# A change to a kernel

A Trainium2 kernel in raw Bass. Each change is traced through the code before it is run; then its result is given, and at the end why.

## The inputs

From the reference program:

~~~python
D_MODEL = 1024
BATCH = 1
SEQ = 512
DEPTH = 2
EPS = 1e-6
ROPE_BASE = 10000.0
MASK_VALUE = -1e30
LOG_FLOOR = 1e-20
HG_HEADS = 4
HG_DK = 128
HG_DV = 128
HG_WIDTH = HG_HEADS * HG_DV
HG_CHUNK = 64
MLA_HEADS = 8
MLA_D_NOPE = 64
MLA_D_ROPE = 32
MLA_D_V = 64
MLA_D_C = 256
MLA_D_CQ = 768
MLA_WIDTH = MLA_HEADS * MLA_D_V
MLA_Q_BLOCK = 128
RET_HEADS = 4
RET_DK = 64
RET_DV = 128
RET_WIDTH = RET_HEADS * RET_DV
RET_CHUNK = 128
IN_SIZES = (
    HG_HEADS * HG_DK, HG_HEADS * HG_DK, HG_WIDTH, HG_WIDTH,
    MLA_D_CQ, MLA_D_C, MLA_D_ROPE, MLA_WIDTH,
    RET_HEADS * RET_DK, RET_HEADS * RET_DK, RET_WIDTH, RET_WIDTH,
    D_MODEL, D_MODEL, D_MODEL,
)
D_IN = sum(IN_SIZES)
kernel_name = "hybrid_hgrn2_mla_retention_block"
_drawn_inputs = setup_inputs
def setup_inputs(seed: int = 0) -> dict:
    key = jax.random.key(seed)
    ks = jax.random.split(key, 20)
    f32 = jnp.float32
    def nrm(k, shape, fan_in):
        return jax.random.normal(k, shape, f32) * (fan_in ** -0.5)
    def gain(k, shape):
        return 1.0 + 0.01 * jax.random.normal(k, shape, f32)
    return {
        "x": jax.random.normal(ks[0], (BATCH, SEQ, D_MODEL), f32),
        "c": jax.random.normal(ks[1], (BATCH, D_MODEL), f32),
        "positions": jnp.broadcast_to(jnp.arange(SEQ, dtype=jnp.int32), (BATCH, SEQ)),
        "norm_g": gain(ks[2], (DEPTH, D_MODEL)),
        "w_mod": 0.5 * nrm(ks[3], (DEPTH, D_MODEL, 3 * D_MODEL), D_MODEL),
        "b_mod": 0.01 * jax.random.normal(ks[4], (DEPTH, 3 * D_MODEL), f32),
        "w_in": nrm(ks[5], (DEPTH, D_MODEL, D_IN), D_MODEL),
        "hg_lb_logits": 0.5 * jax.random.normal(ks[6], (DEPTH, HG_HEADS * HG_DK), f32),
        "hg_onorm_g": gain(ks[7], (DEPTH, HG_DV)),
        "mla_g_cq": gain(ks[8], (DEPTH, MLA_D_CQ)),
        "mla_w_uq": nrm(ks[9], (DEPTH, MLA_D_CQ, MLA_HEADS * (MLA_D_NOPE + MLA_D_ROPE)), MLA_D_CQ),
        "mla_g_ckv": gain(ks[10], (DEPTH, MLA_D_C)),
        "mla_w_ukv": nrm(ks[11], (DEPTH, MLA_D_C, MLA_HEADS * (MLA_D_NOPE + MLA_D_V)), MLA_D_C),
        "w_pa": nrm(ks[12], (DEPTH, HG_WIDTH, D_MODEL), HG_WIDTH),
        "w_pb": nrm(ks[13], (DEPTH, MLA_WIDTH, D_MODEL), MLA_WIDTH),
        "w_pc": nrm(ks[14], (DEPTH, RET_WIDTH, D_MODEL), RET_WIDTH),
        "w_out": nrm(ks[15], (DEPTH, D_MODEL, D_MODEL), D_MODEL),
        "final_g": gain(ks[16], (D_MODEL,)),
    }
def setup_inputs(seed=0):
    import zlib
    import numpy as np
    out = dict(_drawn_inputs(seed))
    spreads = {}
    factors = {'norm_g': 8.0,
     'b_mod': 5.592,
     'hg_lb_logits': 8.0,
     'hg_onorm_g': 8.0,
     'mla_g_cq': 8.0,
     'mla_w_uq': 2.892,
     'mla_g_ckv': 8.0,
     'final_g': 5.726}
    for name, (base, spread) in spreads.items():
        noise = np.random.default_rng([zlib.crc32(name.encode()), seed]).standard_normal(out[name].shape)
        drawn = base * np.exp(spread * noise) if base else spread * noise
        out[name] = __import__('jax').numpy.asarray(drawn.astype(out[name].dtype))
    for name, factor in factors.items():
        out[name] = (out[name] * factor).astype(out[name].dtype)
    return out
~~~

## The kernel

This version passes the check below. Parts that the changes do not touch are left out, as marked.

~~~python
from contextlib import ExitStack
import concourse.bass as bass
import numpy as np
from concourse import mybir
F32 = mybir.dt.float32
F32R = mybir.dt.float32r
BF16 = mybir.dt.bfloat16
I32 = mybir.dt.int32
U32 = mybir.dt.uint32
ACT = mybir.ActivationFunctionType
ALU = mybir.AluOpType
AX = mybir.AxisListType
P = 128
D_MODEL, SEQ, DEPTH = 1024, 512, 2
DT = D_MODEL // P
CH = SEQ // P
HG_HEADS, HG_DK = 4, 128
MLA_HEADS, NOPE, ROPE, MLA_DV, D_C, D_CQ = 8, 64, 32, 64, 256, 768
RET_HEADS, RET_DK, RET_DV = 4, 64, 128
CQT, CKT = D_CQ // P, D_C // P
EPS = 1e-6
MLA_SCALE = float(NOPE + ROPE) ** -0.5
SIG_MIN = -44.0
TWO_PI = (6.28125, 0.0019340515136718750, 1.2556659146e-6)
LOG_FLOOR = 1e-20
assert np.exp(SIG_MIN) > LOG_FLOOR
ROUND = 12582912.0
PI_BELOW = 3.1415925
PRO_RING = 8
assert 2 * DT - PRO_RING >= DT
TABLE_SET = "natural_log_exp_and_others"
LINKS = {"act": 100, "dve": 60}
LEVELS = (64, 32, 16, 8, 4)
BASE = 4
OFF = {}
_at = 0
for _n, _s in (("a_q", 512), ("a_f", 512), ("a_i", 512), ("a_g", 512), ("b_cq", D_CQ), ("b_ckv", D_C), ("b_kr", ROPE),
               ("b_g", 512), ("c_q", 256), ("c_k", 256), ("c_v", 512), ("c_g", 512),
               ("m_a", D_MODEL), ("m_b", D_MODEL), ("m_c", D_MODEL)):
    OFF[_n] = _at
    _at += _s
NORM_TILES = {"cq_norm": range(CQT // 2), "cq_rest": range(CQT // 2, CQT), "ckv_norm": range(CKT)}
MERGES = ("ma", "mb", "mc")
RING = 3
SLOT = DT * P
def merge_items(b):
    order = [("m", 0), ("m", 1), ("m", 2), ("p", 0), ("m", 3), ("m", 4), ("p", 1), ("m", 5), ("m", 6), ("p", 2),
             ("m", 7), ("p", 3)]
    return [(k + b, j) for k, j in order]
def tiles_of(item):
    kind = item[0]
    if kind in ("pa", "pb", "pc"):
        return [(4, P, 0, 2 * P), (4, P, P, 2 * P)]
    if kind == "mla":
        return [(CQT, P, 0, P), (CKT, P, CQT * P, P)]
    return [(DT, P, 0, P)]
def elements_of(item):
    return sum(nk * m for nk, m, _, _ in tiles_of(item))
def build_schedule():
    s = [("norm",)]
    def item(kind, j):
        s.append(("item", kind, j))
    def hg_first(h):
        return ([("hg_lv", h - 1, 4), ("hg_lv", h - 1, 5)],
                [("hg_lv", h - 1, 6), ("hg_lv", h - 1, 7), ("hz", h, 1), ("hz", h, 2), ("hg_cross", h - 1)],
                [("hz", h, 3), ("hg_pv", h - 1), ("hg_lv", h, 0), ("hg_lv", h, 1), ("hg_out", h - 1)],
                [("hg_v", h), ("hg_lv", h, 2), ("hg_lv", h, 3)])
    for h in range(HG_HEADS):
        for kind, steps in zip(("f", "q", "i", "g"), hg_first(h)):
            item(kind, h)
            if (kind, h) == ("i", 0):
                item("cq", 0)
            s += [t for t in steps if t[1] >= 0]
    h = HG_HEADS
    item("cq", 1)
    s += hg_first(h)[0]
    item("cq", 2)
    s += [t for t in hg_first(h)[1] if t[0] != "hz"]
    item("cq", 3)
    s += [("hg_pv", h - 1)]
    item("cq", 4)
    s += [("hg_out", h - 1)]
    item("cq", 5)
    item("ckv", 0)
    s.append(("cq_norm",))
    item("ckv", 1)
    s.append(("cq_rest",))
    item("kr", 0)
    s.append(("ckv_norm",))
    ma = merge_items("a")
    item(*ma[0])
    s.append(("kr_rope",))
    for it in ma[1:-3]:
        item(*it)
    item("mla", 0)
    item(*ma[-3])
    s.append(("mla_qk", 0))
    item("mla", 1)
    item(*ma[-2])
    item(*ma[-1])
    item("bg", 0)
    for h in range(MLA_HEADS):
        s += [("mla_s", h, 3), ("mla_s", h, 2)]
        if h:
            s.append(("mla_pv", h - 1))
        if h + 1 < MLA_HEADS:
            s.append(("mla_qk", h + 1))
        else:
            s.append(("ret_rope", "rq", 0))
        if h % 2 == 1 and h + 1 < MLA_HEADS:
            item("bg", (h + 1) // 2)
        s += [("mla_t", h, 3), ("mla_t", h, 2), ("mla_s", h, 1), ("mla_s", h, 0)]
        item(*(("mla", h + 2) if h + 2 < MLA_HEADS else ("rq", h + 2 - MLA_HEADS)))
        s += [("mla_t", h, 1), ("mla_t", h, 0)]
    rest = [("rk", 0), ("rk", 1)] + [("rv", h) for h in range(RET_HEADS)]
    after = [("ret_rope", "rq", 1), ("ret_rope", "rk", 0), ("ret_rope", "rk", 1)] + [("ret_v", h) for h in range(RET_HEADS)]
    for it, t in zip(rest, after):
        item(*it)
        if it == ("rk", 0):
            s.append(("mla_pv", MLA_HEADS - 1))
        s.append(t)
    mb = merge_items("b")
    for h in range(RET_HEADS):
        s += [("ret_s", h, 0), ("ret_s", h, 1)]
        item(*mb[3 * h])
        if h == 0:
            s.append(after[-1])
        s += [("ret_s", h, 2), ("ret_s", h, 3)]
        item("cg", h)
        s += [("ret_pv", h)]
        item(*mb[3 * h + 1])
        if h + 1 < RET_HEADS:
            s.append(("ret_out", h))
        item(*mb[3 * h + 2])
    s.append(("ret_out", RET_HEADS - 1))
    for k, j in merge_items("c"):
        item(k, j)
    for j in range(DT):
        item("wo", j)
    s.append(("end",))
    return s
SCHEDULE = build_schedule()
ITEMS = [s[1:] for s in SCHEDULE if s[0] == "item"]
N_ITEMS = len(ITEMS)
ITEM_AT = {it: n for n, it in enumerate(ITEMS)}
ITEM_BASE = np.concatenate([[0], np.cumsum([elements_of(it) * P for it in ITEMS])]).astype(int).tolist()
assert N_ITEMS % RING == 0
STREAM = ("st0", "st1")
BANKS = ("st0", "st1", "s0", "s1", "w0", "w1", "o", "misc")
def build_uses():
    count = dict.fromkeys(BANKS, 0)
    uses = {}
    def use(bank, key):
        uses[key] = (bank, count[bank])
        count[bank] += 1
    out = 0
    for s in SCHEDULE:
        kind = s[0]
        if kind == "norm":
            use("misc", ("ssq",))
        elif kind == "item":
            for t in range(len(tiles_of(s[1:]))):
                use(STREAM[out % 2], (s[1:], t))
                out += 1
        elif kind == "hg_lv":
            if 1 <= s[2] <= 6:
                use(("s0", "s1")[(s[2] - 1) % 2], ("lv", s[1], s[2] - 1))
            if s[2] == 7:
                use("w0", ("cross0", s[1]))
                use("w1", ("cross1", s[1]))
        elif kind in ("hg_pv", "ret_pv"):
            use("o", (kind, s[1]))
        elif kind in ("hg_out", "ret_out", "cq_norm", "ckv_norm", "ret_rope", "ret_v"):
            use("misc", s)
        elif kind == "hg_v":
            use("w0", s)
        elif kind == "mla_qk":
            use("misc", ("mla_v", s[1]))
        elif kind == "mla_s":
            use(("s0", "s1")[s[2] % 2], s)
        elif kind == "mla_t":
            use(("w0", "w1")[s[2] % 2], s)
        elif kind == "mla_pv":
            use("o", s)
        elif kind == "ret_s":
            use(("s0", "s1")[s[2] % 2], s)
        elif kind == "mod_sum":
            use("w1", s)
    return uses, count
MOD_W = 512
MOD_SECTIONS = D_MODEL * 3 // MOD_W
def add_mod_steps():
    steps = []
    for sec in range(MOD_SECTIONS):
        for k in range(DT):
            steps.append(("mod_acc", sec, k))
        steps.append(("mod_sum", sec))
    out = []
    n = 0
    total = N_ITEMS - 12
    for s in SCHEDULE:
        out.append(s)
        if s[0] == "item":
            n += 1
            while steps and len(steps) > (total - n) * (MOD_SECTIONS * (DT + 1)) / total:
                out.append(steps.pop(0))
    assert not steps
    return out
SCHEDULE = add_mod_steps()
USES, BANK_USES = build_uses()
EARLY = ("hz", "hg_lv", "mod_acc")
LATER = ("hg_v", "hg_out", "mla_pv", "ret_out")
def mixers_first():
    out, group, later, i = [], [], [], -1
    for s in SCHEDULE + [("item",)]:
        if s[0] == "item":
            out += [t for t in group if t[0] in EARLY]
            out += later + [t for t in group if t[0] == "item"]
            out += [t for t in group if t[0] not in EARLY + LATER + ("item",)]
            later = [t for t in group if t[0] in LATER]
            i += 1
            group = [s]
            if i < N_ITEMS:
                out.append(("split", i + RING - 1))
        else:
            group.append(s)
    assert not later
    return out
MIXERS_FIRST = mixers_first()
CUR = {}
_at = 0
for _n, _s in (("b_gate", DT), ("logits", DEPTH * HG_HEADS), ("sel", DEPTH), ("onorm", 1), ("g_cq", CQT), ("g_ckv", CKT)):
    CUR[_n] = (_at, _at + _s)
    _at += _s
N_CUR = _at
NXT = {"norm_g": (0, DT), "b_shift": (DT, 2 * DT), "b_scale": (2 * DT, 3 * DT)}
N_NXT = 3 * DT
CST = {}
_at = 0
for _n, _s in (("ident", P), ("ones", P), ("perm_ret", P), ("m64", P), ("m32", P), ("m16", P),
               ("m8", P), ("m4", P), ("mbase", P), ("reset", SEQ), ("neg", P), ("inv_mla", 1), ("inv_ret", 1),
               ("eps", 1), ("one", 1), ("half_pi", 1), ("c", DT), ("final_g", DT)):
    CST[_n] = (_at, _at + _s)
    _at += _s
N_CST = _at
def bank_of(key):
    return USES[key][0]
GATES = HG_HEADS * 2 + MLA_HEADS // 2 + RET_HEADS
PAIRS = MLA_HEADS // 2
PER_LAYER = {
    **{f"{s}_{b}": n for s in ("full", "free") for b, n in BANK_USES.items()},
    **{f"raw_in{i}": 16 * (N_ITEMS // RING) for i in range(RING)},
    **{f"mod_in{i}": 16 * (MOD_SECTIONS * DT // 2) for i in range(2)},
    "mod_done": MOD_SECTIONS * DT, "params_in": 32, "decay_in": 16, "lb_d_ready": 1, "lb_e_ready": 1,
    "w_hi_ready": N_ITEMS, "w_lo_ready": N_ITEMS,
    "sq_sum_ready": 1, "norm_t": DT, "norm_hi": DT, "h_ready": DT, "x_sq": DT, "x_sum": DT - 1,
    "mg_t": DT, "mg_hi_ready": DT, "mg_ready": DT,
    "rstd_ready": 3 + HG_HEADS + RET_HEADS + MLA_HEADS,
    "gate_sig": GATES, "silu_done": GATES, "sigma_ready": 3 * DT,
    "hz_ln": HG_HEADS, "hz_u": HG_HEADS, "hz_s": HG_HEADS, "hz_f": HG_HEADS, "hz_l": HG_HEADS, "b_ready": HG_HEADS,
    "d_ready": 7 * HG_HEADS, "e_ready": 7 * HG_HEADS, "x_built": 7 * HG_HEADS,
    "o_sq_ready": HG_HEADS + RET_HEADS,
    "y_t_ready": HG_HEADS + PAIRS + RET_HEADS, "y_hi_ready": HG_HEADS + PAIRS + RET_HEADS,
    "y_ready": HG_HEADS + PAIRS + RET_HEADS,
    "cq_sq": CQT + CKT, "cq_sum": CQT + CKT, "cqn_t": CQT + CKT, "cqn_hi": CQT + CKT, "cqn_ready": CQT + CKT,
    "q_ready": MLA_HEADS, "k_ready": MLA_HEADS, "p_max": CH * MLA_HEADS, "ret_qk_ready": 4,
    "act_link": LINKS["act"], "dve_link": LINKS["dve"],
}
class Counter:
    def __init__(self, eng, layer, per_layer):
        self.eng, self.layer, self.per_layer = eng, layer, per_layer
        self.asked, self.own = {}, {}
        self.base, self.value = {}, eng.alloc_register(name="wait_value")
    def at(self, sem, k):
        self.asked[id(sem)] = max(k, self.asked.get(id(sem), 0))
        n = self.per_layer[id(sem)]
        if n not in self.base:
            self.base[n] = self.eng.alloc_register(name=f"layer_times_{n}")
            self.eng.reg_mul(self.base[n], self.layer, n)
        self.eng.reg_add(self.value, self.base[n], k)
        return self.value
    def new(self, sem, k):
        return self.asked.get(id(sem), 0) < k
    def use(self, banks, key):
        b, k = USES[key]
        return self.at(banks[b], k + 1)
    def made(self, sem):
        self.own[id(sem)] = self.own.get(id(sem), 0) + 1
        return self.at(sem, self.own[id(sem)])
def build(nc, x_t, positions, cst, decay, params_cur, params_nxt, w_stream, w_mod, w_mod_first, out_t):
    ctx = ExitStack()
    with ctx:
        def sb(name, shape, dt=F32):
            return ctx.enter_context(nc.sbuf_tensor(name, shape, dt))
        def sem(name):
            return ctx.enter_context(nc.semaphore(name))
        x = sb("x", [P, DT, SEQ])
        h_hi = sb("h_hi", [P, DT, SEQ], F32R)
        h_lo = sb("h_lo", [P, DT, SEQ], F32R)
        raw = sb("raw", [P, RING, SLOT])
        w_hi = sb("w_hi", [P, RING, SLOT], F32R)
        w_lo = sb("w_lo", [P, RING, SLOT], F32R)
        mod_w = sb("mod_w", [P, 2, MOD_W])
        mod_acc = sb("mod_acc", [P, MOD_W])
        cs = sb("cs", [P, N_CST])
        cos_mla, sin_mla = sb("cos_mla", [P, SEQ]), sb("sin_mla", [P, SEQ])
        cos_ret, sin_ret = sb("cos_ret", [P, SEQ]), sb("sin_ret", [P, SEQ])
        ident_bf, neg_bf = sb("ident_bf", [P, P], BF16), sb("neg_bf", [P, P], BF16)
        v_ones = sb("v_ones", [P, CH, 3 * MLA_DV])
        rstd = sb("rstd", [P, SEQ])
        gate_x, gate_t = sb("gate_x", [P, 2, SEQ]), sb("gate_t", [P, 2, SEQ])
        t1, t2, y_t = sb("t1", [P, SEQ]), sb("t2", [P, SEQ]), sb("y_t", [P, SEQ])
        sq_t, sq_sum = sb("sq_t", [P, SEQ]), sb("sq_sum", [P, SEQ])
        cur = sb("cur", [P, N_CUR])
        nxt = sb("nxt", [P, N_NXT])
        shift, scale_g, gate = sb("shift", [P, DT]), sb("scale_g", [P, DT]), sb("gate", [P, DT])
        cond, cond_t = sb("cond", [P, DT]), sb("cond_t", [P, DT])
        lb, one_lb = sb("lb", [P, HG_HEADS]), sb("one_lb", [P, HG_HEADS])
        lb_e = sb("lb_e", [P, DEPTH, HG_HEADS])
        lb_t = sb("lb_t", [P, HG_HEADS])
        centre = sb("centre", [P, SEQ // BASE])
        g_last = sb("g_last", [P, CH])
        carry = sb("carry", [P, 1])
        neg_max = sb("neg_max", [P, CH])
        arena = nc.sbuf_base + (-nc.sbuf_base) % 64
        KB = 1024
        def at(name, offset, shape, dt=F32):
            return nc.alloc_sbuf_tensor_at(name, shape, dt, offset=arena + offset)
        hg_q, hg_k, hg_b = at("hg_q", 0, [P, 2, SEQ]), at("hg_k", 4 * KB, [P, 2, SEQ]), at("hg_b", 8 * KB, [P, 2, SEQ])
        hg_e, hg_x = at("hg_e", 12 * KB, [P, 2, SEQ]), at("hg_x", 16 * KB, [P, 2, SEQ])
        hg_at = (at("hg_at0", 20 * KB, [P, CH, SEQ]), at("hg_at1", 40 * KB, [P, CH, SEQ]))
        hg_kd = at("hg_kd", 28 * KB, [P, 3 * P])
        hg_qc = at("hg_qc", 64 * KB, [P, 3, 3 * P])
        hg_vt = at("hg_vt", 69 * KB, [P, SEQ])
        hg_v = at("hg_v", 71 * KB, [P, 2, CH, P])
        hg_g = at("hg_g", 75 * KB, [P, 2, SEQ])
        hz_a, hz_b, hz_c = at("hz_a", 79 * KB, [P, SEQ]), at("hz_b", 81 * KB, [P, SEQ]), at("hz_c", 83 * KB, [P, SEQ])
        cq_hi, cq_lo = at("cq_hi", 0, [P, CQT, SEQ], F32R), at("cq_lo", 12 * KB, [P, CQT, SEQ], F32R)
        ckv_hi, ckv_lo = at("ckv_hi", 24 * KB, [P, CKT, SEQ], F32R), at("ckv_lo", 28 * KB, [P, CKT, SEQ], F32R)
        cq_raw, ckv_raw = at("cq_raw", 32 * KB, [P, CQT, SEQ]), at("ckv_raw", 44 * KB, [P, CKT, SEQ])
        mla_q, mla_kv = at("mla_q", 64 * KB, [P, 2, SEQ]), at("mla_kv", 68 * KB, [P, 2, SEQ])
        mla_p, mla_pt = at("mla_p", 72 * KB, [P, 2, SEQ]), at("mla_pt", 76 * KB, [P, CH, SEQ])
        mla_g = at("mla_g", 84 * KB, [P, 2, SEQ])
        ckv_sum = at("ckv_sum", 88 * KB, [P, SEQ])
        k_rope = at("k_rope", 90 * KB, [P, SEQ])
        o_sq = at("o_sq", 90 * KB, [P, SEQ])
        ret_q, ret_k = at("ret_q", 0, [P, 2, SEQ]), at("ret_k", 4 * KB, [P, 2, SEQ])
        ret_v = at("ret_v", 8 * KB, [P, RET_HEADS, CH, P])
        ret_sc = at("ret_sc", 16 * KB, [P, CH, SEQ])
        ret_decay = at("ret_decay", 24 * KB, [P, RET_HEADS, SEQ])
        yc_hi, yc_lo = at("yc_hi", 64 * KB, [P, CH, SEQ], F32R), at("yc_lo", 72 * KB, [P, CH, SEQ], F32R)
        ret_vt = (at("ret_vt0", 80 * KB, [P, SEQ]), at("ret_vt1", 88 * KB, [P, SEQ]))
        ret_g = at("ret_g", 82 * KB, [P, SEQ])
        merged = at("merged", 32 * KB, [P, DT, SEQ])
        y_hi, y_lo = at("y_hi", 48 * KB, [P, CH, SEQ], F32R), at("y_lo", 56 * KB, [P, CH, SEQ], F32R)
        sigma = at("sigma", 84 * KB, [P, 3, SEQ])
        arena_end = arena + 92 * KB
        assert arena_end <= nc.sbuf_usable_end, (arena_end, nc.sbuf_usable_end)
        mg_hi, mg_lo = at("mg_hi", 0, [P, DT, SEQ], F32R), at("mg_lo", 16 * KB, [P, DT, SEQ], F32R)
        pro_w = at("pro_w", 0, [P, PRO_RING, D_MODEL])
        pro_acc = at("pro_acc", 32 * KB, [P, 2 * D_MODEL])
        pos_i = at("pos_i", 40 * KB, [P, SEQ], I32)
        pos_f, ang, turn = at("pos_f", 42 * KB, [P, SEQ]), at("ang", 44 * KB, [P, SEQ]), at("turn", 46 * KB, [P, SEQ])
        red = at("red", 48 * KB, [P, 4, SEQ])
        o_t = at("o_t", 0, [P, DT, SEQ])
        def c(name):
            a, b = CST[name]
            return cs[:, a:b]
        def pc(name):
            a, b = CUR[name]
            return cur[:, a:b]
        def pn(name):
            a, b = NXT[name]
            return nxt[:, a:b]
        def diagonal(t):
            a = t[:, :, 0:P]
            steps = [list(v) for v in a.ap]
            steps[-2][0] += P
            return bass.AP(tensor=a.tensor, offset=a.offset, ap=steps)
        ident, ones, eps, one = c("ident"), c("ones"), c("eps"), c("one")
        bank = {n: ctx.enter_context(nc.psum_tensor("ps_" + n, [P, SEQ], F32)) for n in BANKS}
        per_layer = {}
        def signal(name):
            s = sem(name)
            per_layer[id(s)] = PER_LAYER[name]
            return s
        full = {n: signal("full_" + n) for n in BANKS}
        free = {n: signal("free_" + n) for n in BANKS}
        raw_in = [signal(f"raw_in{i}") for i in range(RING)]
        mod_in = [signal(f"mod_in{i}") for i in range(2)]
        w_hi_ready = signal("w_hi_ready")
        w_lo_ready = signal("w_lo_ready")
        sq_sum_ready = signal("sq_sum_ready")
        act_link, dve_link = signal("act_link"), signal("dve_link")
        rstd_ready = signal("rstd_ready")
        norm_t, norm_hi, h_ready = signal("norm_t"), signal("norm_hi"), signal("h_ready")
        gate_sig, silu_done, sigma_ready = (signal(n) for n in ("gate_sig", "silu_done", "sigma_ready"))
        hz_ln, hz_u, hz_s, hz_f, hz_l = (signal(n) for n in ("hz_ln", "hz_u", "hz_s", "hz_f", "hz_l"))
        b_ready, d_ready, e_ready, x_built = (signal(n) for n in ("b_ready", "d_ready", "e_ready", "x_built"))
        o_sq_ready, y_t_ready, y_hi_ready, y_ready = (signal(n) for n in ("o_sq_ready", "y_t_ready", "y_hi_ready", "y_ready"))
        cq_sq, cq_sum, cqn_t, cqn_hi, cqn_ready = (signal(n) for n in ("cq_sq", "cq_sum", "cqn_t", "cqn_hi", "cqn_ready"))
        q_ready, k_ready, p_max = (signal(n) for n in ("q_ready", "k_ready", "p_max"))
        ret_qk_ready, decay_in = signal("ret_qk_ready"), signal("decay_in")
        mg_t, mg_hi_ready, mg_ready = (signal(n) for n in ("mg_t", "mg_hi_ready", "mg_ready"))
        x_sq, x_sum = signal("x_sq"), signal("x_sum")
        params_in, lb_d_ready, lb_e_ready = (signal(n) for n in ("params_in", "lb_d_ready", "lb_e_ready"))
        mod_done = signal("mod_done")
        names = ("const_in", "x_in", "pos_in", "par_in", "cond_e", "pro_link", "pro_mod_done", "pro_mod_sum", "pro_mod_read",
                 "angles", "tables", "pro_sq", "pro_sum", "fin_sum", "fin_link", "fin_rstd", "fin_out", "stored")
        (const_in, x_in, pos_in, par_in, cond_e, pro_link, pro_mod_done, pro_mod_sum, pro_mod_read, angles, tables, pro_sq,
         pro_sum, fin_sum, fin_link, fin_rstd, fin_out, stored) = (sem(n) for n in names)
        pro_in = [sem(f"pro_in{i}") for i in range(PRO_RING)]
        block = ctx.enter_context(nc.Block())
        @block.sync
        def _(sp):
            sp.dma_start(cs[:], cst).then_inc(const_in, 16)
            for j in range(0, DT, 2):
                sp.dma_start(x[:, j:j + 2, :], x_t[:, j:j + 2, :]).then_inc(x_in, 16)
            with sp.Fori(0, DEPTH) as layer:
                e = Counter(sp, layer, per_layer)
                for i, it in enumerate(ITEMS):
                    n = elements_of(it)
                    sp.wait_ge(w_lo_ready, e.at(w_lo_ready, i + 1))
                    src = w_stream[layer, ITEM_BASE[i]:ITEM_BASE[i] + P * n].rearrange("(p n) -> p n", p=P)
                    sp.dma_start(raw[:, i % RING, 0:n], src).then_inc(raw_in[i % RING], 16)
            for j in range(DT):
                sp.wait_ge(fin_out, j + 1)
                sp.dma_start(out_t[:, j, :], o_t[:, j, :]).then_inc(stored, 16)
            sp.wait_ge(stored, 16 * DT)
        @block.gpsimd
        def _(pool):
            pool.sem_inc(w_lo_ready, RING)
            for j in range(DT):
                pool.wait_ge(pro_sq, j + 1)
                src = (sq_t, o_sq)[j % 2][:]
                if j == 0:
                    nc.gpsimd.tensor_copy(sq_sum[:], src).then_inc(pro_sum, 1)
                else:
                    nc.gpsimd.tensor_tensor(sq_sum[:], sq_sum[:], src, ALU.add).then_inc(pro_sum, 1)
                pool.wait_ge(pro_sum, j + 1)
            with pool.Fori(0, DEPTH) as layer:
                e = Counter(pool, layer, per_layer)
                for i, it in enumerate(ITEMS):
                    n = elements_of(it)
                    pool.wait_ge(w_hi_ready, e.at(w_hi_ready, i + 1))
                    nc.gpsimd.tensor_tensor(w_lo[:, i % RING, 0:n], raw[:, i % RING, 0:n],
                                            w_hi[:, i % RING, 0:n].bitcast(F32), ALU.subtract).then_inc(w_lo_ready, 1)
        @block.tensor
        def _(pe):
            pe.wait_ge(const_in, 16)
            for j in range(2 * DT):
                if j % DT == 0:
                    pe.wait_ge(pro_mod_done, DT + j)
                last = nc.tensor.matmul(bank["misc"][:, j:j + 1], pro_acc[:, j * P:(j + 1) * P], ones[:, 0:1],
                                        start=True, stop=True)
            last.then_inc(pro_mod_sum, 1)
            with pe.Fori(0, DEPTH) as layer:
                e = Counter(pe, layer, per_layer)
                def take(key):
                    b, k = USES[key]
                    if k > 0:
                        if e.new(free[b], k):
                            pe.wait_ge(free[b], e.at(free[b], k))
                    return bank[b]
                def done(ins, key):
                    ins.then_inc(full[bank_of(key)], 1)
                def moving(kind, t, k):
                    if kind == "pa":
                        if e.new(y_ready, k + 1):
                            pe.wait_ge(y_ready, e.at(y_ready, k + 1))
                        return y_hi[:, k, :], y_lo[:, k, :]
                    if kind == "pb":
                        if e.new(y_ready, CH + k + 1):
                            pe.wait_ge(y_ready, e.at(y_ready, CH + k + 1))
                        return y_hi[:, k, :], y_lo[:, k, :]
                    if kind == "pc":
                        if e.new(y_ready, 2 * CH + k + 1):
                            pe.wait_ge(y_ready, e.at(y_ready, 2 * CH + k + 1))
                        return yc_hi[:, k, :], yc_lo[:, k, :]
                    if kind == "mla" and t == 0:
                        if e.new(cqn_ready, k + 1):
                            pe.wait_ge(cqn_ready, e.at(cqn_ready, k + 1))
                        return cq_hi[:, k, :], cq_lo[:, k, :]
                    if kind == "mla":
                        if e.new(cqn_ready, CQT + k + 1):
                            pe.wait_ge(cqn_ready, e.at(cqn_ready, CQT + k + 1))
                        return ckv_hi[:, k, :], ckv_lo[:, k, :]
                    if kind == "wo":
                        if e.new(mg_ready, k + 1):
                            pe.wait_ge(mg_ready, e.at(mg_ready, k + 1))
                        return mg_hi[:, k, :], mg_lo[:, k, :]
                    if e.new(h_ready, k + 1):
                        pe.wait_ge(h_ready, e.at(h_ready, k + 1))
                    return h_hi[:, k, :], h_lo[:, k, :]
                def first_items():
                    dst = [take((it, 0)) for it in ITEMS[:2]]
                    behind = 3
                    for step in range(DT + behind):
                        for i, k in ((0, step), (1, step - behind)):
                            if not 0 <= k < DT:
                                continue
                            if k == 0:
                                pe.wait_ge(w_lo_ready, e.at(w_lo_ready, RING + i + 1))
                            hi, lo = moving("f", 0, k)
                            wh, wl = w_hi[:, i, k * P:(k + 1) * P], w_lo[:, i, k * P:(k + 1) * P]
                            nc.tensor.matmul(dst[i][:], wh, hi, start=(k == 0), stop=False)
                            nc.tensor.matmul(dst[i][:], wh, lo, start=False, stop=False)
                            last = nc.tensor.matmul(dst[i][:], wl, hi, start=False, stop=(k == DT - 1))
                            if k == DT - 1:
                                done(last, (ITEMS[i], 0))
                def item(it):
                    i = ITEM_AT[it]
                    pe.wait_ge(w_lo_ready, e.at(w_lo_ready, RING + i + 1))
                    for t, (nk, m, first, step) in enumerate(tiles_of(it)):
                        dst = take((it, t))
                        for k in range(nk):
                            hi, lo = moving(it[0], t, k)
                            a = first + k * step
                            wh, wl = w_hi[:, i % RING, a:a + m], w_lo[:, i % RING, a:a + m]
                            nc.tensor.matmul(dst[0:m, :], wh, hi, start=(k == 0), stop=False)
                            nc.tensor.matmul(dst[0:m, :], wh, lo, start=False, stop=False)
                            last = nc.tensor.matmul(dst[0:m, :], wl, hi, start=False, stop=(k == nk - 1))
                        done(last, (it, t))
                def transposes(key, src):
                    dst = take(key)
                    for k in range(CH):
                        last = nc.tensor.transpose(dst[:, k * P:(k + 1) * P], src(k), ident)
                    done(last, key)
                def swap_halves(key, perm, src, rows):
                    dst = take(key)
                    done(nc.tensor.matmul(dst[0:rows, :], perm[0:rows, 0:rows], src, start=True, stop=True), key)
                def column_sums(key, src):
                    dst = take(key)
                    done(nc.tensor.matmul(dst[:], ones, src, start=True, stop=True), key)
                def weighted_values(key, values, weights):
                    dst = take(key)
                    for k in range(CH):
                        last = nc.tensor.matmul(dst[:, k * P:], values(k), weights[:, k, k * P:],
                                                start=(k == 0), stop=(k == CH - 1))
                    done(last, key)
                for s in SCHEDULE:
                    kind = s[0]
                    if kind == "norm":
                        pe.wait_ge(sq_sum_ready, e.at(sq_sum_ready, 1))
# ... lines 545 to 583 left out
                    elif kind in ("cq_norm", "ckv_norm"):
                        pe.wait_ge(cq_sum, e.at(cq_sum, CQT if kind == "cq_norm" else CQT + CKT))
                        column_sums(s, (sq_sum if kind == "cq_norm" else ckv_sum)[:])
                    elif kind == "ret_rope":
                        pe.wait_ge(free[bank_of((s[1:], 0))], e.use(free, (s[1:], 0)))
# ... lines 589 to 645 left out
        def _(act):
            A = nc.scalar.activation
# ... lines 648 to 666 left out
            with act.Fori(0, DEPTH) as layer:
                e = Counter(act, layer, per_layer)
                gated = []
                def split(i):
                    if i >= N_ITEMS:
                        return
                    n = elements_of(ITEMS[i])
                    act.wait_ge(raw_in[i % RING], e.at(raw_in[i % RING], 16 * (i // RING + 1)))
                    if i >= RING:
                        before = (ITEMS[i - RING], len(tiles_of(ITEMS[i - RING])) - 1)
                        act.wait_ge(full[bank_of(before)], e.use(full, before))
                    A(w_hi[:, i % RING, 0:n], raw[:, i % RING, 0:n], ACT.Copy).then_inc(w_hi_ready, 1)
                def rsqrt_of(key, width):
                    act.wait_ge(full[bank_of(key)], e.use(full, key))
                    src = bank[bank_of(key)]
                    A(rstd[:], src[:], ACT.Ln, scale=1.0 / width, bias=eps).then_inc(free[bank_of(key)], 1)
                    act.wait_ge(free[bank_of(key)], e.use(free, key))
                    A(rstd[:], rstd[:], ACT.Exp, scale=-0.5).then_inc(rstd_ready, 1)
# ... lines 685 to 709 left out
                def copy_out(key, dst, src=None):
                    act.wait_ge(full[bank_of(key)], e.use(full, key))
                    src = bank[bank_of(key)] if src is None else src
                    A(dst, src[:], ACT.Copy).then_inc(free[bank_of(key)], 1)
                def item(it):
                    i = ITEM_AT[it]
                    kind, j = it
                    if kind in ("q", "g", "bg", "cg", "ma", "mb", "mc"):
                        gate(it)
                        return
                    if kind == "f":
                        act.wait_ge(free[bank_of((it, 0))], e.use(free, (it, 0)))
                        A(hz_b[:], hz_a[:], ACT.Exp, scale=-1.0).then_inc(act_link, 1)
                        act.wait_ge(act_link, e.made(act_link))
                        A(hz_b[:], hz_b[:], ACT.Ln, bias=one).then_inc(hz_ln, 1)
                        act.wait_ge(hz_ln, e.made(hz_ln))
                        A(hz_c[:], hz_b[:], ACT.Exp, scale=-1.0).then_inc(act_link, 1)
                        return
                    if kind == "i":
                        copy_out((it, 0), hg_vt[:])
                    elif kind in ("cq", "ckv"):
                        n = j if kind == "cq" else CQT + j
                        act.wait_ge(full[bank_of((it, 0))], e.use(full, (it, 0)))
                        src = bank[bank_of((it, 0))]
                        if n >= 1:
                            act.wait_ge(cq_sum, e.at(cq_sum, n))
                        A(sq_t[:], src[:], ACT.Square).then_inc(cq_sq, 1)
                        copy_out((it, 0), cq_raw[:, j, :] if kind == "cq" else ckv_raw[:, j, :], src)
                    elif kind == "kr":
                        act.wait_ge(full[bank_of((it, 0))], e.use(full, (it, 0)))
                        src = bank[bank_of((it, 0))]
                        copy_out((it, 0), k_rope[:], src)
                    elif kind == "mla":
                        act.wait_ge(full[bank_of((it, 0))], e.use(full, (it, 0)))
                        src = bank[bank_of((it, 0))]
                        if j >= 2:
                            act.wait_ge(full[bank_of(("mla_s", j - 2, 0))], e.use(full, ("mla_s", j - 2, 0)))
                            act.wait_ge(full[bank_of(("mla_s", j - 2, 1))], e.use(full, ("mla_s", j - 2, 1)))
                        A(mla_q[:, j % 2, :], src[:], ACT.Copy, scale=MLA_SCALE).then_inc(free[bank_of((it, 0))], 1)
                        copy_out((it, 1), mla_kv[:, j % 2, :])
                    elif kind in ("rq", "rk"):
                        act.wait_ge(full[bank_of((it, 0))], e.use(full, (it, 0)))
                        src = bank[bank_of((it, 0))]
                        if kind == "rq" and j == 0:
                            act.dma_start(ret_decay[:], decay).then_inc(decay_in, 16)
                        copy_out((it, 0), (ret_q if kind == "rq" else ret_k)[:, j, :], src)
                    elif kind == "rv":
                        if j >= 2:
                            act.wait_ge(full[bank_of(("ret_v", j - 2))], e.use(full, ("ret_v", j - 2)))
                        copy_out((it, 0), ret_vt[j % 2][:])
                    elif kind == "pc":
                        for m in (2 * j, 2 * j + 1):
                            act.wait_ge(mg_t, e.at(mg_t, m + 1))
                            A(mg_hi[:, m, :], merged[:, m, :], ACT.Copy).then_inc(mg_hi_ready, 1)
                    elif kind == "wo":
                        act.wait_ge(free[bank_of((it, 0))], e.use(free, (it, 0)))
                        if j >= 1:
                            act.wait_ge(x_sum, e.at(x_sum, j))
                        A(sq_t[:], x[:, j, :], ACT.Square).then_inc(x_sq, 1)
# ... lines 769 to 895 left out
        def _(dve):
            V = nc.vector
            links = [0]
            def link(ins):
                links[0] += 1
                ins.then_inc(pro_link, 1)
                dve.wait_ge(pro_link, links[0])
# ... lines 903 to 946 left out
            with dve.Fori(0, DEPTH) as layer:
# ... lines 948 to 950 left out
                def lo_part(dst, full_value, hi, sig):
                    V.tensor_tensor(dst, full_value, hi.bitcast(F32), ALU.subtract).then_inc(sig, 1)
                def rope(key, src, cos, sin, dst, sig):
                    r, swapped = src
                    dve.wait_ge(full[bank_of(key)], e.use(full, key))
                    ps = bank[bank_of(key)]
                    V.tensor_tensor(t1[swapped, :], r, cos[swapped, :], ALU.mult).then_inc(dve_link, 1)
                    dve.wait_ge(dve_link, e.made(dve_link))
                    V.tensor_tensor(t2[swapped, :], ps[swapped, :], sin[swapped, :], ALU.mult).then_inc(free[bank_of(key)], 1)
                    dve.wait_ge(free[bank_of(key)], e.use(free, key))
                    V.tensor_tensor(dst, t1[swapped, :], t2[swapped, :], ALU.add).then_inc(sig, 1)
                    dve.wait_ge(sig, e.made(sig))
                def mla_rope(t, dst, sig):
                    r, swapped = slice(NOPE, NOPE + ROPE), slice(NOPE + ROPE, P)
                    V.tensor_tensor(t1[r, :], t[r, :], cos_mla[r, :], ALU.mult).then_inc(dve_link, 1)
                    dve.wait_ge(dve_link, e.made(dve_link))
                    V.tensor_tensor(t2[r, :], t[swapped, :], sin_mla[swapped, :], ALU.mult).then_inc(dve_link, 1)
                    dve.wait_ge(dve_link, e.made(dve_link))
                    V.tensor_tensor(dst, t1[r, :], t2[r, :], ALU.add).then_inc(sig, 1)
                    dve.wait_ge(sig, e.made(sig))
# ... lines 971 to 984 left out
                def silu(it, dst, factor=1.0):
                    waiting.append((bounded(it), dst, factor))
                def finish_silu():
                    while waiting:
                        n, dst, factor = waiting.pop(0)
                        dve.wait_ge(gate_sig, e.at(gate_sig, sum(g[0] not in MERGES for g in gated[:n + 1])))
                        V.scalar_tensor_tensor(dst, gate_x[:, n % 2, :], factor, gate_t[:, n % 2, :], ALU.mult, ALU.mult)\
                            .then_inc(silu_done, 1)
                        dve.wait_ge(silu_done, e.made(silu_done))
                def item(it):
                    kind, j = it
                    if kind == "f":
                        dve.wait_ge(full[bank_of((it, 0))], e.use(full, (it, 0)))
                        V.tensor_scalar(hz_a[:], bank[bank_of((it, 0))][:], SIG_MIN, None, ALU.max)\
                            .then_inc(free[bank_of((it, 0))], 1)
                        dve.wait_ge(free[bank_of((it, 0))], e.use(free, (it, 0)))
                    elif kind == "q":
                        silu(it, hg_q[:, j % 2, :], HG_DK ** -0.5)
                    elif kind == "g":
                        silu(it, hg_g[:, j % 2, :])
                    elif kind == "bg":
                        silu(it, mla_g[:, j % 2, :])
                    elif kind == "cg":
                        silu(it, ret_g[:])
                    elif kind in MERGES:
                        bounded(it)
                    elif kind in ("cq", "ckv"):
                        n = j if kind == "cq" else CQT + j
                        dve.wait_ge(cq_sq, e.at(cq_sq, n + 1))
                        total = (sq_sum if kind == "cq" else ckv_sum)[:]
                        if j == 0:
                            V.tensor_copy(total, sq_t[:]).then_inc(cq_sum, 1)
                            dve.wait_ge(cq_sum, e.made(cq_sum))
                        else:
                            V.tensor_tensor(total, total, sq_t[:], ALU.add).then_inc(cq_sum, 1)
                            dve.wait_ge(cq_sum, e.made(cq_sum))
                    elif kind in ("pa", "pb", "pc"):
                        mixer = "abc".index(kind[1])
                        for t in range(2):
                            m = 2 * j + t
                            dve.wait_ge(full[bank_of((it, t))], e.use(full, (it, t)))
                            ps = bank[bank_of((it, t))]
                            dve.wait_ge(sigma_ready, e.at(sigma_ready, mixer * DT + m + 1))
                            dst = merged[:, m, :] if mixer == 0 else t1[:]
                            V.tensor_tensor(dst, ps[:], sigma[:, m % 3, :], ALU.mult).then_inc(free[bank_of((it, t))], 1)
                            dve.wait_ge(free[bank_of((it, t))], e.use(free, (it, t)))
                            if mixer == 1:
                                V.tensor_tensor(merged[:, m, :], merged[:, m, :], t1[:], ALU.add).then_inc(dve_link, 1)
                                dve.wait_ge(dve_link, e.made(dve_link))
                            elif mixer == 2:
                                V.tensor_tensor(merged[:, m, :], merged[:, m, :], t1[:], ALU.add).then_inc(mg_t, 1)
                                dve.wait_ge(mg_t, e.made(mg_t))
                        if mixer == 2:
                            for m in (2 * j, 2 * j + 1):
                                dve.wait_ge(mg_hi_ready, e.at(mg_hi_ready, m + 1))
                                lo_part(mg_lo[:, m, :], merged[:, m, :], mg_hi[:, m, :], mg_ready)
                    elif kind == "wo":
                        dve.wait_ge(full[bank_of((it, 0))], e.use(full, (it, 0)))
                        ps = bank[bank_of((it, 0))]
                        V.scalar_tensor_tensor(x[:, j, :], ps[:], gate[:, j:j + 1], x[:, j, :], ALU.mult, ALU.add).then_inc(free[bank_of((it, 0))], 1)
                        dve.wait_ge(free[bank_of((it, 0))], e.use(free, (it, 0)))
                        if j >= 1:
                            add_square(j - 1)
# ... lines 1048 to 1062 left out
                def add_square(j):
                    dve.wait_ge(x_sq, e.at(x_sq, j + 1))
                    ins = V.tensor_copy(sq_sum[:], sq_t[:]) if j == 0 else V.tensor_tensor(sq_sum[:], sq_sum[:], sq_t[:], ALU.add)
                    if j < DT - 1:
                        ins.then_inc(x_sum, 1)
                        dve.wait_ge(x_sum, e.made(x_sum))
                    else:
                        ins.then_inc(sq_sum_ready, 1)
# ... lines 1071 to 1108 left out
                        def v(t):
                            return t.rearrange("p (c s m) -> p c s m", s=2, m=LEVELS[n])
# ... lines 1111 to 1118 left out
                        def v(t):
                            return t.rearrange("p (c m) -> p c m", m=P)
# ... lines 1121 to 1141 left out
                def y_out(n, hi, lo):
                    dve.wait_ge(y_hi_ready, e.at(y_hi_ready, n + 1))
                    lo_part(lo, y_t[:], hi, y_ready)
                rstd_uses = [0]
                def next_rstd():
                    rstd_uses[0] += 1
                    dve.wait_ge(rstd_ready, e.at(rstd_ready, rstd_uses[0]))
# ... lines 1149 to 1320 left out
    def put(name, a):
        cs[:, CST[name][0]:CST[name][1]] = a
# ... lines 1323 to 1346 left out
def columns(v, tiles):
    return np.moveaxis(v.reshape(*v.shape[:-1], tiles, P), -1, -2)
def item_weights(item, l, a):
    kind, j = item
    w_in = a["w_in"][l]
    def cols(w, first, n):
        return w[:, first:first + n].reshape(-1, P, n).transpose(1, 0, 2)
    def swapped(w):
        return np.concatenate([w[:, :, ROPE // 2:], w[:, :, :ROPE // 2]], 2)
    at = {"q": "a_q", "f": "a_f", "i": "a_i", "g": "a_g", "cq": "b_cq", "ckv": "b_ckv", "bg": "b_g", "rq": "c_q", "rk": "c_k",
          "rv": "c_v", "cg": "c_g", "ma": "m_a", "mb": "m_b", "mc": "m_c"}
    if kind in at:
        return cols(w_in, OFF[at[kind]] + P * j, P).reshape(P, -1)
# ... lines 1360 to 1366 left out
    if kind in ("pa", "pb", "pc"):
# ... lines 1368 to 1378 left out
        def put(name, v):
            cur[l][:, CUR[name][0]:CUR[name][1]] = v
# ... lines 1381 to 1401 left out
def kernel(**inputs):
    import concourse.bacc as _bacc
    from concourse.bass_utils import run_bass_kernel_spmd as _run
    arrays = {n: np.ascontiguousarray(v) for n, v in lay_out(inputs).items()}
    nc = _bacc.Bacc("TRN2", target_bir_lowering=False, num_devices=1, dynamic_dma_scratch_size=1024)
    ins = [nc.dram_tensor(n, list(v.shape), mybir.dt.from_np(v.dtype), kind="ExternalInput").ap() for n, v in arrays.items()]
    out = nc.dram_tensor("out_t", [P, DT, SEQ], F32, kind="ExternalOutput").ap()
    build(nc, *ins, out)
    r = _run(nc, [arrays], core_ids=[0])
    out = r.results[0]["out_t"]
    return np.ascontiguousarray(out.transpose(1, 0, 2).reshape(D_MODEL, SEQ).T).reshape(1, SEQ, D_MODEL)
~~~

## The check

Each version is built for the chip and then run in the instruction-level simulator with its race detector on. The run must end, and the outputs must be finite and agree with the reference within bounds. A version can fail by a data race, a semaphore race, a deadlock, NaN or inf, wrong values, a read of memory that it has not written, or a refusal by the build. The simulator fills memory that was never written with NaN and refuses most reads of bytes that still belong to an earlier tile.

## Change 1, to the kernel above

~~~diff
--- before.py
+++ after.py
@@ -65,18 +65,19 @@
                 [("hg_lv", h - 1, 6), ("hg_lv", h - 1, 7), ("hz", h, 1), ("hz", h, 2), ("hg_cross", h - 1)],
                 [("hz", h, 3), ("hg_pv", h - 1), ("hg_lv", h, 0), ("hg_lv", h, 1), ("hg_out", h - 1)],
                 [("hg_v", h), ("hg_lv", h, 2), ("hg_lv", h, 3)])
+    ma = merge_items("a")
     for h in range(HG_HEADS):
         for kind, steps in zip(("f", "q", "i", "g"), hg_first(h)):
             item(kind, h)
-            if (kind, h) == ("i", 0):
-                item("cq", 0)
+            if kind == "i":
+                item("cq", h)
             s += [t for t in steps if t[1] >= 0]
     h = HG_HEADS
-    item("cq", 1)
+    item(*ma[0])
     s += hg_first(h)[0]
-    item("cq", 2)
+    item(*ma[1])
     s += [t for t in hg_first(h)[1] if t[0] != "hz"]
-    item("cq", 3)
+    item(*ma[2])
     s += [("hg_pv", h - 1)]
     item("cq", 4)
     s += [("hg_out", h - 1)]
@@ -87,10 +88,9 @@
     s.append(("cq_rest",))
     item("kr", 0)
     s.append(("ckv_norm",))
-    ma = merge_items("a")
-    item(*ma[0])
+    item(*ma[3])
     s.append(("kr_rope",))
-    for it in ma[1:-3]:
+    for it in ma[4:-3]:
         item(*it)
     item("mla", 0)
     item(*ma[-3])
~~~

### Trace

1. The hunks, in order.
 - Hunk 1 hoists `ma = merge_items("a")`. `cq` j = 0..3 now follow `i` of heads 0..3, touching `cq_raw` tiles 0..3, `sq_t`, `sq_sum` and the stream banks. `ma[0..2]`, that is ("ma",0), ("ma",1), ("ma",2), replace cq 1..3 among the head-3 tail steps, touching `gate_x`, `gate_t`, `sigma` and `sigma_ready`.
 - Hunk 2 drops the later `ma[0]`, issues `ma[3]` = ("pa",0) after `ckv_norm`, and starts the remainder at `ma[4]`.

2. Is every item emitted exactly once? cq 0..3 come in the loop, then cq 4 and 5. The `ma` entries are 0,1,2, then 3, then 4..8, then -3, -2, -1: twelve. The item total is unchanged, so `N_ITEMS % RING == 0` stands. `ITEM_BASE`, `USES` and the ring slots are all derived from the new order. `ITEMS[:2]` is still f 0, q 0, as `first_items` needs. This closes.

3. Do early cq tiles collide with HGRN2 buffers? `cq_raw` starts at 32 KB with 2 KB per tile, so tiles 0..3 fill 32..40 KB. `hg_at0` is 20..28 KB, `hg_kd` is 28..29.5 KB, `hg_at1` is 40..48 KB. No overlap. Tile 4 (40..42 KB) does overlap `hg_at1`, but cq 4 remains after `("hg_pv", 3)`. `pro_acc` at 32..40 KB is read only in the prologue, and cq 0 already wrote there at the same point.

4. Does spreading cq disturb the sums? ACT waits `cq_sum` at n before overwriting `sq_t`; at cq 1 it waits for 1, which DVE raises at cq 0. At cq 3 it waits for 3. The accumulator `sq_sum` was already live from `i` 0 onward, and `o_sq` is a separate buffer at 90 KB. The order of `cq_sq` counts is still 0..7. Nothing breaks here.

5. Which bytes does the moved `ma` group write? `sigma = at("sigma", 84 * KB, [P, 3, SEQ])` has 2 KB slots: slot 0 is 84..86, slot 1 is 86..88, slot 2 is 88..90 KB. The reader uses `sigma[:, m % 3, :]`. The body of `gate` is left out, but DVE reads `sigma` after `sigma_ready` at `mixer * DT + m + 1`, so ma 0, 1, 2 must have filled slots 0, 1, 2.
 Against `hz_c` (83..85 KB): slot 0 overlaps its last KB. The last `hz` step is ("hz",3,3), ahead of `g` 3 and of ma 0. The hz readers and the gate's waits are left out, so this is not the basis of the verdict.

6. Who else owns slot 2? `ckv_sum = at("ckv_sum", 88 * KB, [P, SEQ])` is 88..90 KB, exactly slot 2. Formerly ma 0..2 all came after `("ckv_norm",)`, when `ckv_sum` was dead. The new order is ma 2, hg_pv 3, cq 4, hg_out 3, cq 5, ckv 0, cq_norm, ckv 1, cq_rest, kr, ckv_norm, pa 0, kr_rope, ma 3, ma 4, pa 1.

7. Follow it. At ckv 0 (`j == 0`), DVE runs `V.tensor_copy(total, sq_t[:])` with `total` = `ckv_sum`, replacing sigma for m = 2. At ckv 1 it adds the second square. PE reads the sum properly for `ckv_norm`. At pa 1, t = 0, m = 2: DVE waits `sigma_ready` 3, which was met long before, and multiplies `ps` by `sigma[:, 2, :]`. Those bytes now hold a sum of two squared compressed-KV values instead of a sigmoid. The next writer of slot 2 is ma 5, which comes after pa 1 in the item list, so nothing restores it. `mixers_first` moves mixer steps but does not reorder items, so it cannot save this.

8. Is it reported as a race first? DVE's overwrite follows its wait on `cq_sq` = 7, raised by ACT's Square of ckv 0, which is behind the ma 2 gate on ACT. The Trainium skill states that the ScalarE queue is strict FIFO. The kernel leans on that too: Square's PSUM read in `cq` is protected against PE's reuse by the later `copy_out` increment on `free`. The two writes are thus ordered, and the pa 1 read follows on DVE through the `cq_sum` wait. The outcome is ordered corruption.

9. Remaining places: `pa` 0 writes `merged` tiles 0 and 1 (32..36 KB) after `cq_rest`, as before. `gate_x` alternates two slots; `bounded` and `gate` are left out. The `gated` order is unchanged: g 3, ma 0, ma 1, ma 2.

10. Weighing: the overlap at 88..90 KB happens in both layers on every schedule. Merged tile 2 gets the wrong gate: finite, but far off, and it spreads through `w_out` to every output column. An unordered report on the same bytes is the lesser alternative. The forecast is wrong values.

Verdict before the run: it gives wrong values (chance of passing: 4 in 100).

### Result

The version read memory that it had not written, or went out of bounds.

~~~text
RuntimeError: Attempt to read data for sbuf tensor sigma_91 (id: 87) accessed memory that's potentially conflicting with
  - ckv_sum_75 (line 328, 
~~~

## Trying a fix

Steps 6 and 7 found this fault. The message names `sigma` read over `ckv_sum`: both hold 88 to 90 KB, slot 2 of `sigma`, and the ckv 0 copy follows ma 2 but precedes pa 1. The simulator refuses the read before values are compared. The message is cut after line 328.

~~~diff
--- before.py
+++ after.py
@@ -342,5 +342,5 @@
         mla_p, mla_pt = at("mla_p", 72 * KB, [P, 2, SEQ]), at("mla_pt", 76 * KB, [P, CH, SEQ])
         mla_g = at("mla_g", 84 * KB, [P, 2, SEQ])
-        ckv_sum = at("ckv_sum", 88 * KB, [P, SEQ])
+        ckv_sum = at("ckv_sum", 79 * KB, [P, SEQ])
         k_rope = at("k_rope", 90 * KB, [P, SEQ])
         o_sq = at("o_sq", 90 * KB, [P, SEQ])
~~~

At 79 to 81 KB the sum takes the bytes of `hz_a`, dead after head 3, and ends before `sigma` at 84 KB. `mla_pt` claims those bytes only after `ckv_norm`. The arena total and all counts stay. The run reached pa 1 before failing, so a deadlock earlier is unlikely. The remaining risk is a later race, for example where `sigma` slot 0 meets `hz_c` at 84 to 85 KB, whose readers are left out. Chance of passing: 86 in 100.

The patched version passed the check.

The pass confirms that `ckv_sum` and `sigma` no longer clash; the patched version was not run on a chip. The patch cures the fault: slot 2 keeps its gate until ("pa", 1) has read it. It adds no wait and keeps the change's whole order. That `hz_a` is dead after head 3, and that `mla_pt` claims the bytes only after `ckv_norm`, rest partly on left-out lines. The printed message names no instruction, so the try's statement that the run reached pa 1 is an inference from the schedule.

## Why change 1 failed

The deciding rule is in the check's statement: most reads through one tensor's name of bytes that another tensor wrote last are refused. That the refused read is DVE's at ("pa", 1) is likely.

Before the change, order alone protected the shared bytes: ("ma", 2) followed `("ckv_norm",)`, so the sum was dead before slot 2 held a gate.

A chip would be harmed: by the code, the gate for merged tile 2 would be sums of squares (not run).

The trace in hindsight. Steps 6 and 7 found the overlap and the order correctly. Steps 8 and 10 chose the wrong way to fail: "The outcome is ordered corruption" and "The forecast is wrong values". They weighed only a race against a wrong result, assuming that the simulator would carry the overwritten bytes to the comparison.

The check's own text says that the simulator "refuses most reads of bytes that still belong to an earlier tile". `sigma` and `ckv_sum` are separate `at(...)` tensors, so the run most likely stops at ("pa", 1) in the first layer; wherever the refused read is, the run ends before any output is compared.

Step 8 places the gate's write to `sigma` before DVE's overwrite. The gate's body is left out, so the printed lines do not settle that.

The overlap of `hz_c` with `sigma` slot 0 in step 5 is not named in the printed part of the message. The patched version leaves it in place and passed.

To carry over. When a schedule edit moves a write or a read, list every tensor placed over the same bytes and check whether one is now written between a write and its read. If so, and the accesses are ordered, under this checker most reads through the old name are refused before any value is compared.
